# A change to a kernel

A Trainium2 kernel in raw Bass. Each change is traced through the code before it is run; then its result is given, and at the end why.

## The inputs

From the reference program:

~~~python
D_MODEL = 1024
BATCH = 1
SEQ = 256
DEPTH = 2
N_MIXERS = 2
N_CONV_LAYERS = (DEPTH + 1) // 2
N_MLA_LAYERS = DEPTH // 2
N_DENSE_LAYERS = (DEPTH + 1) // 2
N_MOE_LAYERS = DEPTH // 2
CONV_WIDTH = 3
N_HEADS = 8
QK_NOPE_DIM = 128
QK_ROPE_DIM = 64
QK_HEAD_DIM = QK_NOPE_DIM + QK_ROPE_DIM
V_HEAD_DIM = 128
Q_LORA_RANK = 384
KV_LORA_RANK = 256
ROPE_THETA = 10000.0
Q_BLOCK = 128
D_FF_DENSE = 2816
N_EXPERTS = 8
TOP_K = 2
D_FF_EXPERT = 2048
EPS = 1e-6
N_A_LAYERS = (DEPTH + N_MIXERS - 1) // N_MIXERS
N_B_LAYERS = DEPTH // N_MIXERS
ATTN_HEAD_DIM = 128
ATTN_HEADS = D_MODEL // ATTN_HEAD_DIM
MOBA_BLOCK = 256
MOBA_TOPK = 3
Q_CHUNK = 128
SSM_EXPAND = 2
SSM_D_INNER = SSM_EXPAND * D_MODEL
SSM_HEAD_DIM = 64
SSM_HEADS = SSM_D_INNER // SSM_HEAD_DIM
SSM_GROUPS = 8
SSM_HEADS_PER_GROUP = SSM_HEADS // SSM_GROUPS
SSM_STATE = 128
SSM_CONV = 4
SSM_CHUNK = 128
SSM_CONV_DIM = SSM_D_INNER + 2 * SSM_GROUPS * SSM_STATE
D_FF = 2816
_drawn_inputs = setup_inputs
def setup_inputs(seed=0):
    out = dict(first_inputs(seed))
    for name, value in second_inputs(seed + 1).items():
        if name != "x":
            out[name + "_2"] = value
    return out
def setup_inputs(seed=0):
    import zlib
    import numpy as np
    out = dict(_drawn_inputs(seed))
    spreads = {}
    factors = {'mla_q_a_norm': 8.0,
     'mla_kv_a_norm': 5.093,
     'mla_q_norm': 8.0,
     'mla_k_norm': 6.369,
     'attn_q_norm_2': 5.921,
     'attn_k_norm_2': 6.226,
     'ssm_conv_b_2': 3.164,
     'ffn2_norm_2': 5.463,
     'ssm_d_2': 2.784,
     'ssm_norm_2': 10.627}
    for name, (base, spread) in spreads.items():
        noise = np.random.default_rng([zlib.crc32(name.encode()), seed]).standard_normal(out[name].shape)
        drawn = base * np.exp(spread * noise) if base else spread * noise
        out[name] = __import__('jax').numpy.asarray(drawn.astype(out[name].dtype))
    for name, factor in factors.items():
        out[name] = (out[name] * factor).astype(out[name].dtype)
    return out
~~~

## The kernel

This version passes the check below. Parts that the changes do not touch are left out, as marked.

~~~python
import itertools
import numpy as np
import concourse.bass as bass
from concourse import mybir
from concourse.alu_op_type import AluOpType as ALU
from contextlib import ExitStack
F32 = mybir.dt.float32
F32R = mybir.dt.float32r
I32 = mybir.dt.int32
ACT = mybir.ActivationFunctionType
AX = mybir.AxisListType
P = 128
SEQ = 256
# ... lines 14 to 32 left out
SSM_HEADS = 32
SSM_HEAD = 64
GROUPS = 8
PER_GROUP = SSM_HEADS // GROUPS
# ... lines 37 to 42 left out
def program(nc, a, out):
    ctx = ExitStack()
    with ctx:
        def sb(name, shape, dt=F32):
            return ctx.enter_context(nc.sbuf_tensor(name, shape, dt))
        def sem(name):
            return ctx.enter_context(nc.semaphore(name))
# ... lines 50 to 61 left out
        hT_hi = sb("hT_hi", [P, 2 * SEQ], F32R)
# ... lines 63 to 80 left out
        ident_r = sb("ident_r", [P, P], F32R)
        later_r = sb("later_r", [P, P], F32R)
# ... lines 83 to 95 left out
        gu = ctx.enter_context(nc.psum_tensor("gu", [P, 2, 512], F32))
        tp = ctx.enter_context(nc.psum_tensor("tp", [P, 2, 512], F32))
        banks6 = [acc[:, 0], acc[:, 1], acc[:, 2], acc[:, 3], gu[:, 0], gu[:, 1]]
# ... lines 99 to 153 left out
        def norm_bank(f, b):
            return gu[:, b - 2] if f.m == 0 and b >= 2 else tp[:, (f.u0 + b) % 2]
# ... lines 156 to 196 left out
        ml_S, ml_T, ml_Pb = [gu[:, 1], tp[:, 0]], gu[:, 0], tp[:, 1]
# ... lines 198 to 213 left out
        mb_S, mb_T, mb_P = [gu[:, 1], tp[:, 0]], gu[:, 0], tp[:, 1]
# ... lines 215 to 238 left out
        for before, f, after in zip([None] + stages[:-1], stages, stages[1:] + [None]):
# ... lines 240 to 244 left out
        for f, after in zip(stages, stages[3:]):
# ... lines 246 to 277 left out
        pick = [v[:, 2 * P:4 * P] for v in (hT_hi, hT_lo)]
# ... lines 279 to 293 left out
        ssm_z = area(8192, 4096).rearrange("p (t n) -> p t n", t=NT)
        cv_x = [aux[:, 512 * n:512 * n + 512] for n in range(2)]
        si_x = [aux2[:, 0:512], area(12288, 512)]
        tri, ones = small2(128, 0), small2(128, 128)
        skip_bc, bias_bc, alog_bc, decay_rate = [small2(32, 256 + 32 * n) for n in range(4)]
        dt_tok, a_tok = small2(64, 384), small2(64, 448)
        dt_in, dt_abs, dt_exp, dt_z, dt_z2, dt_poly, neg_cum = [small(64, 64 * n) for n in range(7)]
        decay0, exp_cum1 = small(32, 448), small(32, 480)
        m_buf = [aux[:, 0:512], aux[:, 512:1024]]
        cb_buf = [aux[:, 1024:1152], aux[:, 1152:1280]]
        b_tok = aux[:, 1280:1408]
        xdt_buf = [area(12288, 256), area(12544, 256)]
        xdecay, state = aux2[:, 0:256], aux2[:, 256:512]
        ssm_const, ssm_rows, dt_ready, dt_e, a_ready, a_rate, cum_full, cum_neg, cum_exp = [sem(n) for n in (
            "ssm_const", "ssm_rows", "dt_ready", "dt_e", "a_ready", "a_rate", "cum_full", "cum_neg", "cum_exp")]
        dt_copied, dt_tokens = sem("dt_copied"), sem("dt_tokens")
        sx_copy, sx_conv, sx_silu, sz_silu = sem("sx_copy"), sem("sx_conv"), sem("sx_silu"), sem("sz_silu")
        sd_cb, sd_seg, sd_cbe, sd_exp, sd_x, sd_m, sd_y, sd_st, sd_read, sd_sq, sd_root, sd_tok = [sem(n) for n in (
            "sd_cb", "sd_seg", "sd_cbe", "sd_exp", "sd_x", "sd_m", "sd_y", "sd_st", "sd_read", "sd_sq", "sd_root", "sd_tok")]
        sq_junk, y_off = small(256, 0), sb("y_off", [P, 256])[:, :]
# ... lines 314 to 322 stand in the diff
        inv_freq = area(7168, 96)
        pos_int = area(7296, 4).bitcast(I32).rearrange("p (w t) -> p w t", w=2)
        pos_f = area(7312, 4).rearrange("p (w t) -> p w t", w=2)
        ang = area(7328, 3 * 192).rearrange("p (a n) -> p a n", a=3)
        MB_ORDER = [(0, 0), (1, 0), (0, 1), (1, 1), (2, 0), (2, 1)]
        MB_T = (46, 53, 60, 67, 79, 85, 91, 97)
        MB_V = (82, 87, 89, 93, 99, 101, 103, 109)
        def mb_before(table, at):
            return sum(g < at for g in table)
        def mb_bank(c, t):
            return gu[:, t] if c == 0 else acc[:, 2 * ((c + 1) % 2) + t]
        ML_AT = [0, 8, 16, 24, 32, 40, 46, 52, 60, 66, 72, 80, 88, 96]
        ML_SPLIT = (4, 12, 17, 28, 33, 38, 48, 56, 64, 70, 76, 84, 92, 100)
        ML_T = (54, 58, 62, 66, 71, 75, 79, 83)
        ML_R = (53, 60, 71, 77)
        ML_V = (65, 69, 73, 77, 82, 86, 90, 94)
        ML_P = tuple(g + 8 for g in ML_T)
        def ml_bank(c, t):
            return (acc[:, 2 + t], gu[:, t], acc[:, t], acc[:, 2 + t], acc[:, t], acc[:, 2 + t], acc[:, t], acc[:, 2 + t])[c]
        banks_pair = [acc[:, 0:2, :], acc[:, 2:4, :], gu[:, :, :]]
# ... lines 343 to 372 left out
        hT, hT_last = (hT_hi[:, :], hT_lo[:, :]), [v[:, 6:8, :].rearrange("p k n -> p (k n)") for v in A]
        hT_spare = [v[:, 2 * P:4 * P] for v in (hT_hi, hT_lo)]
# ... lines 375 to 418 left out
        def _(pool):
# ... lines 420 to 437 left out
            for name in ("mla_q_norm", "mla_k_norm", "attn_q_norm_2", "attn_k_norm_2"):
                n = a[name].shape[-1]
                pool.dma_start(gains[:, at:at + n], a[name].broadcast_to([P, n])).then_inc(gains_loaded, 16)
                at += n
            pool.dma_start(inv_freq[:, :], a["inv_freq"].broadcast_to([P, 96])).then_inc(pos_loaded, 16)
# ... lines 443 to 450 left out
            for f in stages_used:
# ... lines 452 to 462 left out
                if f.kind == "ssm":
                    pool.memset(tri, 1.0)
                    pool.memset(ones, 1.0)
                    pool.drain()
                    pool.affine_select(out=tri, in_=tri, compare_op=ALU.is_ge, fill=0.0, base=0, pattern=[[1, P]],
                                       channel_multiplier=-1).then_inc(ssm_const, 1)
                    for v, name in ((skip_bc, "ssm_d_2"), (bias_bc, "ssm_dt_bias_2"), (alog_bc, "ssm_a_log_2")):
                        pool.dma_start(v, a[name].broadcast_to([P, SSM_HEADS])).then_inc(ssm_rows, 16)
# ... lines 471 to 479 left out
                if f.kind == "norm" and f.after_next == "mla":
# ... lines 481 to 485 left out
                    for w in range(2):
                        g0 = (QK_NOPE + QK_ROPE) * w + QK_NOPE
                        g1, g2 = [gains[:, g0 + half * n:g0 + half * (n + 1)].unsqueeze(1).broadcast_to([P, NT, half])
# ... lines 489 to 493 left out
                if f.kind == "norm" and f.after_next == "moba":
# ... lines 495 to 497 left out
                    for w in range(2):
                        g0 = 2 * (QK_NOPE + QK_ROPE) + HEAD * w
                        g1, g2 = [gains[:, g0 + half * n:g0 + half * (n + 1)].unsqueeze(1).broadcast_to([P, NT, half])
# ... lines 501 to 535 left out
        def _(act):
            def split_hi(base, k, i, per):
# ... lines 538 to 541 left out
                act.activation(whi[:, n0 % SPLIT, 0:w], raw[:, n0 % RAW, 0:w], ACT.Copy).then_inc(slab_hi, 1)
# ... lines 543 to 552 left out
            def norm_hi(f, bs):
                v, g0 = f.gain
                for b in bs:
                    act.wait_ge(tp_full, f.u0 + b + 1)
                    for j in range(2):
                        r = act.activation(actA_hi[:, 2 * b + j, :], norm_bank(f, b)[:, j * SEQ:(j + 1) * SEQ],
                                           ACT.Copy, scale=col(v, g0 + 2 * b + j))
# ... lines 560 to 580 left out
            def ffn(f):
                C = f.C
                def t_hi(c, i, ex, to=hT):
                    act.wait_ge(tp_full, f.u0 + c + 1 + 2 * i + C * ex)
                    act.activation(to[0], tp[:, (f.u0 + c) % 2], ACT.Copy).then_inc(tp_hi, 1)
                def at(k, i, ex):
# ... lines 587 to 593 left out
                    if kind == "up_b":
                        act.wait_ge(gu_half, f.c0 + c + 1 + 2 * i + C * ex)
                        act.activation(silu_g[:, 0, :], gu[:, 0, 0:FC], ACT.Silu,
                                       scale=n_rstd[:, f.m - 1, 0:1]).then_inc(gu_silu, 1)
                        used(act, f.s0, k, i, C // 2 * ex)
                        act.activation(silu_g[:, 1, :], gu[:, 1, 0:FC], ACT.Silu,
# ... lines 600 to 607 left out
            def routed(f):
                C = f.C
                v, g0 = V_FFN, KT
                def operand(q, kt, odd, base=2):
# ... lines 612 to 614 left out
                    r = act.activation(o[:, kt * P:(kt + 1) * P], acc[in_pair(kt, odd, base)], ACT.Copy, scale=col(v, g0 + kt))
                    if kt % 2 and odd:
                        r.then_inc(xg_hi_done, 1)
                def odd_operand():
                    act.drain()
                    act.activation(xg_hi[1], xg_odd, ACT.Copy).then_inc(odd_hi_done, 1)
                def result(e):
                    act.activation(yg_hi, acc[:, 0:2, :], ACT.Copy).then_inc(yg_hi_done, 1)
                def last_result(n):
# ... lines 624 to 627 left out
                    act.activation(yg_hi[:, 512 * n:512 * n + 512], acc[:, n], ACT.Copy).then_inc(yg_hi_done, 1)
                def at(k, ex, first, last, pair):
# ... lines 630 to 637 left out
                    if kind == "up_b":
                        used(act, f.s0, k, 0, C // 2 * ex)
                        act.activation(silu_g[:, 0, :], gu[:, c % 2, 0:FC], ACT.Silu).then_inc(gu_silu, 2)
                    t = 0 if first and k == 2 else c + 1 if kind == "down" and k != 3 * C - 1 else None
                    if t is not None:
                        act.wait_ge(tp_full, f.u0 + t + 1 + C * ex)
                        bank = tp[:, (f.u0 + t) % 2]
                        if t == 1:
                            act.activation(put[pair[0]], bank[:, 2 * P:4 * P], ACT.Copy)
                        to = hT_spare if last and t == C - 1 else hT
                        act.activation(to[0][:, 0:2 * P], bank[:, 0:2 * P], ACT.Copy).then_inc(tp_hi, 1)
# ... lines 649 to 660 left out
            def mla(f):
                def positions_of(n):
                    return range(ML_AT[n], ML_AT[n] + (6 if n in (5, 6, 8, 9) else 8))
                def down_copied(c):
                    used(act, f.s0, 2 * c + 1)
                    bank, cs = ((gu, slice(Q_RANK, DOWN)), (acc, slice(0, Q_RANK)))[c]
                    for t in range(NT):
                        r = act.activation(mla_dn[:, t, cs], bank[:, t, 0:cs.stop - cs.start], ACT.Copy,
                                           scale=n_rstd[:, f.m - 1, t:t + 1])
                    r.then_inc(ml_down, 1)
                def latent_hi(b):
                    act.wait_ge(tp_full, f.u0 + b + 1)
                    for j in range(2 if b < 2 else 1):
                        kt = 6 + j if b == 0 else 2 * (b - 1) + j
                        v = col(V_KVA, j) if b == 0 else col(V_QA, kt)
                        r = act.activation((actB_hi if b == 0 else actA_hi)[:, kt, :],
                                           tp[:, (f.u0 + b) % 2, j * SEQ:(j + 1) * SEQ], ACT.Copy, scale=v)
# ... lines 678 to 687 left out
                def keys_copied(quad):
                    act.wait_ge(ml_keys, quad + 1)
                    act.wait_ge(lat_root, 1)
                    for t in range(NT):
                        r = act.activation(ml_k[quad][:, t].rearrange("p h n -> p (h n)"), ml_bank(4 * quad, t), ACT.Copy,
# ... lines 693 to 698 left out
                def values_copied(quad):
                    used(act, f.s0, 4 + 3 * quad)
                    for t in range(NT):
                        r = act.activation(ml_v[:, t, 512 * quad:512 * (quad + 1)], ml_bank(4 * quad + 1, t), ACT.Copy,
                                           scale=lat_rstd[:, 1, t:t + 1])
                    r.then_inc(ml_evac, 1)
                def queries_copied(pair):
# ... lines 706 to 709 left out
                    for t in range(NT):
                        r = act.activation(v[:, t], ml_bank(4 * quad + 2 + odd, t)[:, 0:384], ACT.Copy,
# ... lines 712 to 716 left out
                def turned_copied(pair):
# ... lines 718 to 720 left out
                    act.activation(ml_rT[pair % 2], ml_Pb, ACT.Copy).then_inc(ml_rstaged, 1)
                def staged(h):
# ... lines 723 to 725 left out
                    act.activation(ml_qkT[h % 2][:, 0:SEQ], ml_T[:, 0:SEQ], ACT.Copy, scale=ml_gains[:, 2:3])
                    act.activation(ml_qkT[h % 2][:, SEQ:], ml_T[:, SEQ:], ACT.Copy).then_inc(ml_staged, 1)
# ... lines 728 to 736 left out
                def probs_copied(h):
# ... lines 738 to 740 left out
                    act.activation(ml_pT[h % 3], ml_Pb[:, 0:384], ACT.Copy).then_inc(ml_probcopy, 1)
                def values_hi(h):
                    act.wait_ge(ml_values, h + 1)
                    act.activation(actB_hi[:, h, :], ml_T[:, 0:SEQ], ACT.Copy).then_inc(ml_ohi, 1)
# ... lines 745 to 794 left out
            def moba(f):
                def evacuated(c):
# ... lines 797 to 799 left out
                    for t in range(NT):
                        r = act.activation(qkv[:, t, cs], mb_bank(c, t), ACT.Copy, scale=n_rstd[:, f.m - 1, t:t + 1])
# ... lines 802 to 808 left out
                def staged(h):
# ... lines 810 to 812 left out
                    act.activation(mb_qkT[h % 2], mb_T, ACT.Copy).then_inc(mb_staged, 1)
# ... lines 814 to 822 left out
                def probs_copied(h):
# ... lines 824 to 826 left out
                    act.activation(mb_pT[h % 5], mb_P[:, 0:384], ACT.Copy).then_inc(mb_probcopy, 1)
                def values_hi(h):
                    act.wait_ge(mb_values, h + 1)
                    act.activation(actB_hi[:, h, :], mb_T[:, 0:SEQ], ACT.Copy).then_inc(mb_ohi, 1)
# ... lines 831 to 852 left out
            def ssm(f):
                def diagonal_hi(b):
                    v, g0 = V_MIX2, 8
                    act.wait_ge(tp_full, f.u0 + b + 1)
                    for j in range(2):
                        r = act.activation(actB_hi[:, 2 * b + j, :], tp[:, (f.u0 + b) % 2, j * SEQ:(j + 1) * SEQ],
                                           ACT.Copy, scale=col(v, g0 + 2 * b + j))
                    r.then_inc(tp_hi, 1)
                def z_silu(c):
                    used(act, f.s0, (1, 20, 22, 24)[c])
                    for t in range(NT):
                        r = act.activation(ssm_z[:, t, 512 * c:512 * (c + 1)], (gu[:, t], acc[:, 2 + t], acc[:, t], acc[:, 2 + t])[c],
                                           ACT.Silu, scale=n_rstd[:, f.m - 1, t:t + 1])
                    r.then_inc(sz_silu, 1)
                def silu_conv(p):
                    act.wait_ge(sx_conv, p + 1)
                    if 2 <= p < 8:
                        act.wait_ge(tp_full, f.u0 + 4 + p - 1)
                    for b in range(2):
                        o = si_x[p % 2][:, b * SEQ:(b + 1) * SEQ] if p < 8 else ssm_bc[:, 2 * (p - 8) + b, :]
# ... lines 873 to 885 stand in the diff
                    if n == 0:
                        act.wait_ge(sx_silu, 16)
                    for r in range(PER_GROUP):
                        h = PER_GROUP * g + r
                        i = act.activation(m_buf[n % 2][:, r * P:(r + 1) * P], gu[:, 1, r * P:(r + 1) * P], ACT.Exp,
                                           bias=neg_cum[:, SSM_HEADS * t + h:SSM_HEADS * t + h + 1])
                    i.then_inc(sd_exp, 1)
                def step_state(n):
                    act.wait_ge(sd_y, n + 1)
                    act.activation(state, gu[:, 0, 256:512], ACT.Copy).then_inc(sd_st, 1)
                def step_squares(n):
                    g, t = n // 2, n % 2
                    act.wait_ge(sd_read, n + 1)
                    act.activation(sq_junk, ssm_x[:, t, 256 * g:256 * (g + 1)], ACT.Square,
                                   accum_out=qk_ss[:, 0, 8 * t + g:8 * t + g + 1]).then_inc(sd_sq, 1)
                    act.drain()
                def group_hi(b):
                    act.wait_ge(tp_full, f.u0 + 12 + b + 1)
                    used(act, f.s0, 18 if b < 4 else 24)
                    hi_t = actB_hi if b < 4 else actA_hi
                    for j in range(2):
                        r = act.activation(hi_t[:, (2 * b + j) % KT, :], tp[:, 1, j * SEQ:(j + 1) * SEQ],
                                           ACT.Copy, scale=col(V_SNORM, 2 * b + j))
# ... lines 909 to 915 left out
                    diagonal_hi(b)
                act.wait_ge(norm_rstd, f.m)
                z_silu(0)
                ahead(f.s0, 2)
                act.wait_ge(ssm_rows, 48)
                act.activation(decay_rate, alog_bc, ACT.Exp).then_inc(a_rate, 1)
                used(act, f.s0, 2)
                act.activation(dt_heads, dt_psum, ACT.Copy).then_inc(dt_copied, 1)
                for p in range(16):
                    ahead(f.s0, p + 3)
                    used(act, f.s0, p + 3)
                    if p >= 2:
                        act.wait_ge(sx_silu, p - 1)
                    for b in range(2):
                        r = act.activation(cv_x[p % 2][:, b * SEQ:(b + 1) * SEQ], banks6[p % 3][:, b * SEQ:(b + 1) * SEQ],
                                           ACT.Copy, scale=col(V_SCONV, 32 * (TAPS - 1) + 2 * p + b))
                    r.then_inc(sx_copy, 1)
                    if p:
                        silu_conv(p - 1)
                    if p == 1:
                        act.wait_ge(dt_ready, 1)
# ... lines 937 to 943 stand in the diff
                            silu_conv(15)
                            act.wait_ge(cum_neg, 2)
                            act.activation(decay0, decay0, ACT.Exp)
                            act.activation(exp_cum1, exp_cum1, ACT.Exp).then_inc(cum_exp, 1)
                        if g in (168, 184, 200):
                            z_silu((g - 152) // 16)
                        for s in range(16):
                            if g == SD_F[s] + 1:
                                step_copied(s)
                                step_exp(s)
                            if s % 2 == 0 and g == SD_S[s] + 1:
                                step_state(s)
                            if g == SD_S[s] + 4:
                                step_squares(s)
                        for b in range(GROUPS):
                            if g == SD_Y[b] + 1:
                                group_hi(b)
                        if g % 8 == 4 and n < 32:
                            ahead(f.s0, n)
                norm_early(f.after)
                ahead(f.s0, 32)
            def tables():
                act.wait_ge(masks_ready, 2)
                act.activation(ident_r[:, :], ident[:, :], ACT.Copy)
                act.activation(later_r[:, :], aux2[:, 0:P], ACT.Copy)
                act.wait_ge(router_loaded, 16)
                act.activation(router_hi[:, :], router_w[:, :], ACT.Copy).then_inc(router_split, 1)
# ... lines 971 to 981 left out
            for f in stages_used[1:]:
# ... lines 983 to 986 left out
                elif f.kind == "router":
# ... lines 988 to 990 left out
                    act.activation(logits_T, acc[0:EXPERTS, 0, 0:SEQ], ACT.Copy).then_inc(router_copied, 1)
                    act.wait_ge(norm_rstd, f.m)
                    act.activation(rows_hi[:, 0, :], x[:, 0, :], ACT.Copy, scale=n_rstd[:, f.m - 1, 0:1]).then_inc(rows_hi_done, 1)
                    act.wait_ge(router_shift, 1)
                    act.activation(rt[1], rt[0], ACT.Exp).then_inc(router_exp, 1)
                    act.activation(rows_hi[:, 1, :], x[:, 1, :], ACT.Copy, scale=n_rstd[:, f.m - 1, 1:2]).then_inc(rows_hi_done, 1)
# ... lines 997 to 1002 left out
                elif f.kind == "conv_in":
                    for n in range(12):
                        ahead(f.s0, n)
                        g = n // 3
                        if n % 3 == 0:
                            used(act, f.s0, n)
                            act.activation(cT, banks6[n % 3], ACT.Copy).then_inc(conv_c, 1)
                        if n % 3 == 2:
                            act.wait_ge(conv_g, g + 1)
                            act.activation(actB_hi[:, 2 * g:2 * g + 2, :].rearrange("p b n -> p (b n)"), gT,
                                           ACT.Copy).then_inc(conv_hi, 1)
# ... lines 1014 to 1022 left out
        def _(dve):
# ... lines 1024 to 1080 left out
            def ffn(f):
# ... lines 1082 to 1086 left out
                def at(k, i, ex):
# ... lines 1088 to 1095 left out
                    if kind == "up_b":
                        for t in range(NT):
                            dve.wait_ge(gu_silu, 2 * (f.c0 + c) + 1 + t + 4 * i + 2 * C * ex)
                            dve.scalar_tensor_tensor(h_tok[:, t, :], gu[:, t, FC:2 * FC], n_rstd[:, f.m - 1, t:t + 1],
# ... lines 1100 to 1120 left out
            def mla(f):
# ... lines 1122 to 1131 left out
                def rotated(w, v, out, heads):
                    n = NT * heads * QK_ROPE
                    by_cos, by_sin = [z[:, 0:n].rearrange("p (t h n) -> p t h n", t=NT, h=heads) for z in (ml_cos_term, ml_sin_term)]
                    cos, sin = [z[w].unsqueeze(2).broadcast_to([P, NT, heads, QK_ROPE]) for z in (ml_cos, ml_sin)]
# ... lines 1136 to 1142 left out
                def rope_key():
                    dve.wait_ge(ml_down, 1)
                    rotated(1, mla_dn[:, :, LATENT:].unsqueeze(2), ml_key.unsqueeze(2), 1)
                def keys_summed(quad):
# ... lines 1147 to 1151 left out
                    dve.scalar_tensor_tensor(ss, ss, 1.0 / (QK_NOPE + QK_ROPE),
                                             rope_key_mean[:, :].unsqueeze(2).broadcast_to([P, NT, 4]), ALU.mult, ALU.add
                                             ).then_inc(ml_summed, 1)
                def keys_scaled(quad):
                    dve.wait_ge(ml_rstd, 3 * quad + 1)
                    rstd = qk_rstd[:, 1, 8 * quad:8 * quad + 8].rearrange("p (t h) -> p t h", t=NT).unsqueeze(3)
                    dve.tensor_tensor(ml_k[quad], ml_k[quad], rstd.broadcast_to([P, NT, 4, HEAD]), ALU.mult)
                    dve.tensor_tensor(ml_key_rope[quad], ml_key.unsqueeze(2).broadcast_to([P, NT, 4, QK_ROPE]),
                                      rstd.broadcast_to([P, NT, 4, QK_ROPE]), ALU.mult).then_inc(ml_ready, 1)
# ... lines 1161 to 1238 left out
            def moba(f):
# ... lines 1240 to 1247 left out
                def times_cos(w, quad):
                    v, (by_cos, _) = terms(w, quad)
                    dve.drain()
                    dve.tensor_tensor(by_cos, v, mb_cos[w].unsqueeze(2).broadcast_to([P, NT, 4, HEAD]), ALU.mult)
                def times_sin(w, quad):
                    v, (_, by_sin) = terms(w, quad)
                    sin = mb_sin[w].unsqueeze(2).broadcast_to([P, NT, 4, HEAD])
# ... lines 1255 to 1263 left out
                def keys_scaled(quad):
# ... lines 1265 to 1267 left out
                    dve.tensor_tensor(v, v, qk_rstd[:, 1, 8 * quad:8 * quad + 8].rearrange(
                        "p (t h) -> p t h", t=NT).unsqueeze(3).broadcast_to([P, NT, 4, HEAD]), ALU.mult).then_inc(mb_ready, 1)
# ... lines 1270 to 1349 left out
            def routed(f):
# ... lines 1351 to 1374 left out
                def at(k, ex, first, last, pair):
# ... lines 1376 to 1384 left out
                    if kind == "up_b":
                        dve.wait_ge(gu_silu, 2 * (f.c0 + c + 1) + 2 * C * ex)
                        dve.tensor_tensor(h_tok[:, 0, :], gu[:, c % 2, FC:2 * FC], silu_g[:, 0, :], ALU.mult).then_inc(gu_read, 2)
# ... lines 1388 to 1415 left out
            def router(f):
                def row(v):
                    return v.unsqueeze(2).broadcast_to([P, NT, EXPERTS])
# ... lines 1419 to 1478 left out
            def step_sizes_biased():
# ... lines 1480 to 1482 left out
                dve.tensor_tensor(v, dt_turned.rearrange("p (t h) -> p t h", t=NT), bias_bc.unsqueeze(1).broadcast_to([P, NT, SSM_HEADS]), ALU.add)
# ... lines 1484 to 1493 left out
                dve.tensor_tensor(dt_z, dt_exp, dt_z2, ALU.mult)
                dve.drain()
                dve.tensor_tensor(dt_z2, dt_z, dt_z, ALU.mult)
                dve.drain()
                dve.tensor_scalar(dt_poly, dt_z2, 2.0 / 19, 2.0 / 17, ALU.mult, ALU.add)
            def step_sizes_series(powers):
                for k in powers:
                    dve.drain()
                    dve.tensor_tensor(dt_poly, dt_poly, dt_z2, ALU.mult)
                    dve.drain()
                    dve.tensor_scalar(dt_poly, dt_poly, 2.0 / k, None, ALU.add)
            def step_sizes_done():
                dve.drain()
                dve.tensor_tensor(dt_poly, dt_poly, dt_z, ALU.mult)
                dve.tensor_scalar(dt_in, dt_in, 0.0, None, ALU.max)
                dve.drain()
                dve.tensor_tensor(dt_tok, dt_in, dt_poly, ALU.add)
                dve.wait_ge(a_rate, 1)
                dve.tensor_scalar(decay_rate, decay_rate, -1.0, None, ALU.mult)
                dve.drain()
# ... lines 1514 to 1519 stand in the diff
                dve.drain()
                dve.tensor_copy(a_twice, a.unsqueeze(2).broadcast_to([P, NT, 2, SSM_HEADS])).then_inc(a_ready, 1)
            def ssm(f):
                heads = "p (h n) -> p h n"
                def per_head(v):
                    return v.unsqueeze(2).broadcast_to([P, PER_GROUP, SSM_HEAD])
                def diagonal_lo(b):
                    v, g0 = V_MIX2, 8
                    dve.wait_ge(tp_hi, f.h0 + b + 1)
                    for j in range(2):
                        r = dve.scalar_tensor_tensor(actB_lo[:, 2 * b + j, :], tp[:, (f.u0 + b) % 2, j * SEQ:(j + 1) * SEQ],
                                                     col(v, g0 + 2 * b + j),
                                                     actB_hi[:, 2 * b + j, :].bitcast(F32), ALU.mult, ALU.subtract)
                    r.then_inc(tp_read, 1)
                def x_tokens(p):
                    dve.wait_ge(tp_full, f.u0 + 4 + p + 1)
                    dve.tensor_copy(ssm_x[:, :, 256 * p:256 * (p + 1)], tp[:, (f.u0 + p) % 2].rearrange("p (t n) -> p t n", t=NT)
                                    ).then_inc(tp_read, 1)
                def step_x(n):
                    g, t = n // 2, n % 2
                    hs = slice(PER_GROUP * g, PER_GROUP * (g + 1))
                    ts = slice(SSM_HEADS * t + PER_GROUP * g, SSM_HEADS * t + PER_GROUP * (g + 1))
                    xs = ssm_x[:, t, 256 * g:256 * (g + 1)].rearrange(heads, h=PER_GROUP)
                    if n == 0:
                        dve.wait_ge(cum_exp, 1)
                    if n >= 2:
                        dve.wait_ge(sd_y, n - 1)
                    r = dve.tensor_tensor(xdt_buf[n % 2].rearrange(heads, h=PER_GROUP), xs, per_head(dt_tok[:, ts]), ALU.mult)
                    if t == 0:
                        dve.drain()
                        r = dve.tensor_tensor(xdecay.rearrange(heads, h=PER_GROUP), xdt_buf[n % 2].rearrange(heads, h=PER_GROUP),
                                              per_head(decay0[:, hs]), ALU.mult)
# ... lines 1552 to 1561 stand in the diff
                    xs = ssm_x[:, t, 256 * g:256 * (g + 1)]
                    dve.wait_ge(sd_y, n + 1)
                    dve.drain()
                    r = dve.tensor_tensor(xs, xs, tp[:, 0, 0:256], ALU.add)
                    if t:
                        r = dve.tensor_tensor(y_off.rearrange(heads, h=PER_GROUP),
                                              tp[:, 0, 256:512].rearrange(heads, h=PER_GROUP), per_head(exp_cum1[:, hs]), ALU.mult)
                    r.then_inc(sd_free, 1)
                    dve.drain()
                    if t:
                        dve.tensor_tensor(xs, xs, y_off, ALU.add)
                        dve.drain()
                    dve.wait_ge(sz_silu, g // 2 + 1)
                    dve.tensor_tensor(xs, xs, ssm_z[:, t, 256 * g:256 * (g + 1)], ALU.mult).then_inc(sd_read, 1)
                def group_scaled(b):
                    dve.wait_ge(sd_root, b + 1)
                    for t in range(NT):
                        v = ssm_x[:, t, 256 * b:256 * (b + 1)]
                        r = dve.tensor_scalar(v, v, qk_rstd[:, 0, 8 * t + b:8 * t + b + 1], None, ALU.mult)
                    r.then_inc(sd_tok, 1)
                def group_lo(b):
# ... lines 1583 to 1597 left out
                r.then_inc(ssm_diag, 1)
# ... lines 1599 to 1602 left out
                for p in range(16):
# ... lines 1604 to 1626 left out
                    elif p == 9:
                        dve.wait_ge(cum_full, 1)
                        dve.tensor_scalar(neg_cum, gu[:, 1, 0:64], -1.0, None, ALU.mult)
                        dve.tensor_copy(exp_cum1, gu[:, 1, 32:64])
                        dve.drain()
                        dve.tensor_tensor(decay0, gu[:, 1, 64:96], neg_cum[:, 0:32], ALU.add).then_inc(cum_neg, 2)
                        dve.wait_ge(cum_hi, 1)
                        lows = cum_rows[SSM_HEADS:2 * SSM_HEADS]
                        dve.tensor_tensor(lows, cum_T[SSM_HEADS:2 * SSM_HEADS], lows.bitcast(F32), ALU.subtract
                                          ).then_inc(cum_ready, 1)
# ... lines 1637 to 1750 left out
        def _(pe):
# ... lines 1752 to 1757 left out
            def idle_products(bank, n):
                for _ in range(n):
                    pe.matmul(bank.rearrange("p (a n) -> p a n", a=4), zero_r[:, :],
                              zero_r[:, :].unsqueeze(1).broadcast_to([P, 4, P]), start=True, stop=True)
            def norm_T(f, bs):
                for b in bs:
# ... lines 1764 to 1766 left out
                    if not f.deferred:
                        if b == 0 and f.m:
                            idle_products(gu[:, 0], 18)
# ... lines 1770 to 1796 left out
            def rows_slab(f, n, aT_hi, aT_lo, kts, width, banks, start, stop, first=False, between=None):
                sl = (f.s0 + n) % SPLIT
                w = [z[:, sl, 0:len(kts) * width].rearrange("p (k n) -> p k n", n=width) for z in (whi, wlo)]
                for j, kt in enumerate(kts):
# ... lines 1801 to 1804 left out
                    for t in range(NT):
                        ts = slice(t * P, (t + 1) * P)
                        r = three(banks[t][:, 0:width], aT_hi[:, kt, ts], aT_lo[:, kt, ts], w[0][:, j], w[1][:, j],
# ... lines 1808 to 1838 left out
            def ffn(f):
# ... lines 1840 to 1848 left out
                def at(k, i, ex):
# ... lines 1850 to 1878 left out
                    def up(t, kt):
                        ts = slice(t * P, (t + 1) * P)
                        return three(gu[:, t], actA_hi[:, k0 + kt, ts], actA_lo[:, k0 + kt, ts], w[0][:, kt], w[1][:, kt],
# ... lines 1882 to 1904 left out
                    if k == 1:
                        if f.gates is None:
                            pe.wait_ge(x_ready, f.x0)
                        for b in range(4 if f.gates is None else 0):
                            pe.matmul(acc[:, b].rearrange("p (a n) -> p a n", a=4), zero_r[:, :],
                                      zero_r[:, :].unsqueeze(1).broadcast_to([P, 4, P]), start=True, stop=False)
                positions(pe, f, at)
            def mla(f):
# ... lines 1913 to 1942 left out
                def scores(h):
# ... lines 1944 to 1949 left out
                    for t in range(NT):
# ... lines 1951 to 1953 left out
                        r = pe.matmul(ml_S[h % 2][:, 2 * t * P:(2 * t + 1) * P], later_r[:, :], ident_r[:, :], start=False, stop=True)
# ... lines 1955 to 1992 left out
                def down(n):
# ... lines 1994 to 1997 left out
                    for j in range(4):
# ... lines 1999 to 2003 left out
                        for t in range(NT):
                            ts = slice(t * P, (t + 1) * P)
                            r = three((gu, acc)[n // 2][:, t, 0:width], actA_hi[:, kt, ts], actA_lo[:, kt, ts], w[0][:, j], w[1][:, j],
# ... lines 2007 to 2011 left out
                def keys_values(n):
                    quad, sl = n // 7, (f.s0 + n) % SPLIT
                    w = [z[:, sl].rearrange("p (k n) -> p k n", k=2) for z in (whi, wlo)]
                    for part in range(2):
# ... lines 2016 to 2019 left out
                        for j in range(2):
                            for t in range(NT):
                                ts, cs = slice(t * P, (t + 1) * P), slice(512 * part, 512 * (part + 1))
                                r = three(ml_bank(4 * quad + part, t), actB_hi[:, 6 + j, ts], actB_lo[:, 6 + j, ts],
# ... lines 2024 to 2031 left out
                def queries(n):
# ... lines 2033 to 2035 left out
                    for kt in range(3):
                        for t in range(NT):
                            ts = slice(t * P, (t + 1) * P)
                            r = three(ml_bank(4 * (pair // 2) + 2 + pair % 2, t)[:, 0:384], actA_hi[:, kt, ts], actA_lo[:, kt, ts],
# ... lines 2040 to 2043 left out
                def out_part(n, half):
# ... lines 2045 to 2047 left out
                    for j in range(2):
                        kt = 2 * (n - 10) + j
                        for t in range(NT):
                            ts = slice(t * P, (t + 1) * P)
                            r = three(acc[:, 2 * half + t], actB_hi[:, kt, ts], actB_lo[:, kt, ts], w[0][:, j, ns], w[1][:, j, ns],
# ... lines 2053 to 2075 left out
            def moba(f):
# ... lines 2077 to 2090 left out
                def scores(h):
# ... lines 2092 to 2095 left out
                    for t in range(NT):
                        pe.matmul(mb_S[h % 2][:, t * P:(2 * t + 1) * P], qkT[:, t * P:(t + 1) * P], qkT[:, SEQ:SEQ + (t + 1) * P],
                                  start=True, stop=False)
                        r = pe.matmul(mb_S[h % 2][:, 2 * t * P:(2 * t + 1) * P], later_r[:, :], ident_r[:, :], start=False, stop=True)
# ... lines 2100 to 2126 left out
                def projected(n):
# ... lines 2128 to 2133 left out
                    for j in range(4):
# ... lines 2135 to 2139 left out
                        for t in range(NT):
                            ts = slice(t * P, (t + 1) * P)
                            r = three(mb_bank(c, t), actA_hi[:, kt, ts], actA_lo[:, kt, ts], w[0][:, j], w[1][:, j],
# ... lines 2143 to 2146 left out
                def out_part(n, half, beats=False):
# ... lines 2148 to 2150 left out
                    for j in range(2):
                        kt = 2 * (n - 12) + j
                        for t in range(NT):
                            ts = slice(t * P, (t + 1) * P)
                            r = three(acc[:, 2 * half + t], actB_hi[:, kt, ts], actB_lo[:, kt, ts], w[0][:, j, ns], w[1][:, j, ns],
# ... lines 2156 to 2182 left out
            def router(f):
# ... lines 2184 to 2203 left out
                idle_products(gu[:, 0], 22)
# ... lines 2205 to 2211 left out
                idle_products(gu[:, 0], 16)
# ... lines 2213 to 2228 left out
            def routed(f):
                C = f.C
                def rows_back(odd, o, t, cs):
                    ts = slice(t * P, (t + 1) * P)
                    pe.matmul(o, put[odd][:, ts], yg_hi[:, cs], start=True, stop=False)
                    return pe.matmul(o, put[odd][:, ts], yg_lo[:, cs], start=False, stop=True)
# ... lines 2235 to 2252 left out
                def at(k, ex, first, last, pair):
# ... lines 2254 to 2287 left out
                    else:
# ... lines 2289 to 2292 left out
                        for kt in range(4):
                            ks = slice((k0 + kt) * P, (k0 + kt + 1) * P)
                            r = three(gu[:, c % 2], xg_hi[parity][:, ks], xg_lo[parity][:, ks], w[0][:, kt], w[1][:, kt],
# ... lines 2296 to 2305 left out
                idle_products(gu[:, 0], 12)
# ... lines 2307 to 2313 left out
            def ssm(f):
                def diagonal_T(b):
                    u = f.u0 + b
                    pe.wait_ge(tp_read, u - 1)
                    pe.wait_ge(ssm_diag, 1)
                    for j in range(2):
                        for t in range(NT):
                            r = pe.matmul(tp[:, u % 2, (2 * j + t) * P:(2 * j + t + 1) * P],
                                          x[:, t, (2 * b + j) * P:(2 * b + j + 1) * P], rstd_diag[:, t], start=True, stop=True)
                    r.then_inc(tp_full, 1)
                def x_tokens(p):
                    u = f.u0 + 4 + p
                    pe.wait_ge(sx_silu, p + 1)
                    pe.wait_ge(tp_read, u - 1)
                    for t in range(NT):
                        for b in range(2):
                            r = pe.transpose(tp[:, u % 2, (2 * t + b) * P:(2 * t + b + 1) * P],
                                             si_x[p % 2][:, b * SEQ + t * P:b * SEQ + (t + 1) * P], ident[:, :])
                    r.then_inc(tp_full, 1)
                def first(n):
                    g, t = n // 2, n % 2
                    ts = slice(t * P, (t + 1) * P)
                    pe.wait_ge(sx_silu, 13 + g // 2)
                    if n == 0:
                        pe.wait_ge(cum_ready, 1)
                        pe.wait_ge(cum_neg, 2)
                    else:
# ... lines 2341 to 2357 stand in the diff
                    pe.wait_ge(sd_x, n + 1)
                    pe.wait_ge(sd_m, n + 1)
                    if n:
                        pe.wait_ge(sd_free, n)
                    else:
                        pe.wait_ge(tp_read, f.u0 + 12)
                    for r in range(PER_GROUP):
                        hs = slice(r * SSM_HEAD, (r + 1) * SSM_HEAD)
# ... lines 2366 to 2371 stand in the diff
                        pe.wait_ge(sd_st, g + 1)
                        i = pe.matmul(tp[:, 0, 256:512], ssm_bc[:, 8 + g, P:2 * P], state, start=True, stop=True)
                    i.then_inc(sd_y, 1)
                def group_T(b):
                    pe.wait_ge(sd_tok, b + 1)
                    pe.wait_ge(tp_read, f.u0 + 12 + b)
                    for j in range(2):
                        for t in range(NT):
                            r = pe.transpose(tp[:, 1, (2 * j + t) * P:(2 * j + t + 1) * P],
                                             ssm_x[:, t, (2 * b + j) * P:(2 * b + j + 1) * P], ident[:, :])
                    r.then_inc(tp_full, 1)
                def ssd_steps(g):
                    for s in range(16):
                        if g == SD_F[s]:
                            first(s)
                        if g == SD_S[s]:
                            second(s)
                    for b in range(GROUPS):
                        if g == SD_Y[b]:
                            group_T(b)
                def rows(n, act, kts, banks, start, stop, step):
                    sl = (f.s0 + n) % SPLIT
                    w = [z[:, sl].rearrange("p (k n) -> p k n", n=512) for z in (whi, wlo)]
                    for j, kt in enumerate(kts):
# ... lines 2396 to 2399 left out
                        for t in range(NT):
                            ts = slice(t * P, (t + 1) * P)
                            r = three(banks[t], act[0][:, kt, ts], act[1][:, kt, ts], w[0][:, j], w[1][:, j],
# ... lines 2403 to 2414 left out
                for n in range(2):
                    wait_slab(f.s0, n)
                    rows(n, A, halves[n], [gu[:, 0], gu[:, 1]], n == 0, n == 1, diagonal_steps)
                wait_slab(f.s0, 2)
                pe.wait_ge(x_ready, f.x0)
                w = [z[:, (f.s0 + 2) % SPLIT, 0:KT * SSM_HEADS] for z in (whi, wlo)]
                for kt in range(KT):
                    hs = slice(kt * SSM_HEADS, (kt + 1) * SSM_HEADS)
# ... lines 2423 to 2425 left out
                for p in range(16):
# ... lines 2427 to 2430 left out
                    if p == 0:
                        pe.wait_ge(dt_copied, 1)
                        for t in range(NT):
                            r = pe.transpose(dt_turned[:, t * SSM_HEADS:(t + 1) * SSM_HEADS], dt_heads[:, t * P:(t + 1) * P],
                                             ident[0:SSM_HEADS, 0:SSM_HEADS])
# ... lines 2436 to 2438 left out
                    if p == 7:
# ... lines 2440 to 2442 left out
                        for t in range(NT):
                            pe.matmul(gu[:, 1, 32 * t:32 * (t + 1)], tri, a_tok[:, 32 * t:32 * (t + 1)], start=True, stop=True)
                        pe.matmul(gu[:, 1, 64:96], ones, a_tok[:, 0:32], start=True, stop=True)
                        for t in range(NT):
                            r = pe.matmul(cum_T[:, t * P:(t + 1) * P], a_twice[:, t].rearrange("p c h -> p (c h)"), tri,
# ... lines 2448 to 2464 left out
            idle_products(gu[:, 0], 22)
# ... lines 2466 to 2519 left out
def slabs(v):
# ... lines 2521 to 2567 left out
    rows(ssm[:, 3 * D_INNER:], SSM_HEADS, all_k)
# ... lines 2569 to 2599 left out
~~~

## The check

Each version is built for the chip and then run in the instruction-level simulator with its race detector on. The run must end, and the outputs must be finite and agree with the reference within bounds. A version can fail by a data race, a semaphore race, a deadlock, NaN or inf, wrong values, a read of memory that it has not written, or a refusal by the build. The simulator fills memory that was never written with NaN and refuses most reads of bytes that still belong to an earlier tile. The race detector takes semaphore waits and drains, with what follows from them, as order. Queue order serves between TensorE's matmuls and transposes, except in the row-tile case below; on another engine it does not order a compute instruction's write after an earlier compute instruction's read, whatever the distance. It also counts as data races, when nothing orders them, two engines on one PSUM bank and 32-partition quadrant, reads included; two matmuls from different row tiles of one tiling mode into one bank and quadrant; and two Pool instructions in which different Q7 cores both read or both write the same 16 partitions, the cores being counted from each operand's start partition. A wait on an engine's compute instruction covers its earlier compute instructions. Most reads of SBUF or PSUM bytes last written under another tensor's name are refused, padding included.

## Change 1, to the kernel above

~~~diff
--- before.py
+++ after.py
@@ -314,9 +314,9 @@
         dt_heads = y_off[0:SSM_HEADS]
         dt_psum, dt_turned = acc[0:SSM_HEADS, 3, 0:SEQ], acc[:, 3, SEQ:SEQ + 2 * SSM_HEADS]
         a_twice = aux[:, 1024:1152].rearrange("p (t c h) -> p t c h", t=NT, c=2)
-        cum_T, cum_rows = gu[0:2 * SSM_HEADS, 0, 0:SEQ], hT_hi[0:2 * SSM_HEADS, 0:SEQ]
-        head_of = hT_hi[0:2 * SSM_HEADS, SEQ:SEQ + SSM_HEADS]
-        ssm_diag, cum_hi, cum_ready, sd_free = [sem(n) for n in ("ssm_diag", "cum_hi", "cum_ready", "sd_free")]
+        cum_T, cum_rows = gu[0:2 * SSM_HEADS, 0, 0:SEQ], hT_hi[:, 0:SEQ]
+        head_of = hT_hi[:, SEQ:SEQ + SSM_HEADS]
+        ssm_diag, cum_hi, cum_ready, sd_free, sd_bt = [sem(n) for n in ("ssm_diag", "cum_hi", "cum_ready", "sd_free", "sd_bt")]
         SD_F = [153] + [161 + 32 * n // 7 for n in range(15)]
         SD_S = [163] + [g + 7 for g in SD_F[1:]]
         SD_Y = [SD_S[2 * n + 1] + 10 for n in range(GROUPS)]
@@ -873,13 +873,12 @@
                         r = act.activation(o, cv_x[p % 2][:, b * SEQ:(b + 1) * SEQ], ACT.Silu, bias=col(V_SBIAS, 2 * p + b))
                     r.then_inc(sx_silu, 1)
                 def step_copied(n):
-                    act.wait_ge(sd_cb, n + 1)
                     if n >= 2:
                         act.wait_ge(sd_m, n - 1)
                         act.wait_ge(sd_y, n - 1)
                     if n % 2 == 0:
-                        act.activation(b_tok, gu[:, 0, P:2 * P], ACT.Copy)
-                    act.activation(cb_buf[n % 2], gu[:, 0, 0:P], ACT.Copy).then_inc(sd_cbe, 1)
+                        act.wait_ge(sd_cb, n + 1)
+                        act.activation(b_tok, gu[:, 0, P:2 * P], ACT.Copy).then_inc(sd_bt, 1)
                 def step_exp(n):
                     g, t = n // 2, n % 2
                     act.wait_ge(sd_seg, n + 1)
@@ -937,7 +936,7 @@
                         act.activation(dt_exp, dt_abs, ACT.Exp, scale=-1.0).then_inc(dt_e, 1)
                     if p == 8:
                         act.wait_ge(cum_full, 1)
-                        act.activation(cum_rows, cum_T, ACT.Copy).then_inc(cum_hi, 1)
+                        act.activation(cum_rows[0:2 * SSM_HEADS], cum_T, ACT.Copy).then_inc(cum_hi, 1)
                 for n in range(19, 33):
                     for g in range(8 * n, 8 * n + 8):
                         if g == 152:
@@ -1514,6 +1513,7 @@
                 a = a_tok.rearrange("p (t h) -> p t h", t=NT)
                 dve.tensor_tensor(a, dt_tok.rearrange("p (t h) -> p t h", t=NT),
                                   decay_rate.unsqueeze(1).broadcast_to([P, NT, SSM_HEADS]), ALU.mult)
+                dve.memset(hT_hi[2 * SSM_HEADS:P, 0:SEQ + SSM_HEADS].bitcast(F32), 0.0)
                 for c in range(2):
                     dve.tensor_copy(head_of[SSM_HEADS * c:SSM_HEADS * (c + 1)],
                                     ident[SSM_HEADS * c:SSM_HEADS * (c + 1), SSM_HEADS * c:SSM_HEADS * (c + 1)])
@@ -1552,10 +1552,13 @@
                     r.then_inc(sd_x, 1)
                     dve.tensor_tensor(xs, xs, per_head(skip_bc[:, hs]), ALU.mult)
                 def step_m(n):
-                    dve.wait_ge(sd_cbe, n + 1)
+                    dve.wait_ge(sd_cb, n + 1)
+                    dve.tensor_tensor(cb_buf[n % 2], gu[:, 0, 0:P], tri, ALU.mult).then_inc(sd_cbe, 1)
+                    dve.drain()
                     dve.wait_ge(sd_exp, n + 1)
                     m = m_buf[n % 2].rearrange(heads, h=PER_GROUP)
-                    dve.tensor_tensor(m, m, cb_buf[n % 2].unsqueeze(1).broadcast_to([P, PER_GROUP, P]), ALU.mult).then_inc(sd_m, 1)
+                    dve.scalar_tensor_tensor(m, m, 1.0, cb_buf[n % 2].unsqueeze(1).broadcast_to([P, PER_GROUP, P]),
+                                             ALU.min, ALU.mult).then_inc(sd_m, 1)
                 def step_combined(n):
                     g, t = n // 2, n % 2
                     hs = slice(PER_GROUP * g, PER_GROUP * (g + 1))
@@ -2341,17 +2344,16 @@
                         pe.wait_ge(sd_cbe, n)
                         pe.wait_ge(sd_exp, n)
                         if t == 0:
+                            pe.wait_ge(sd_bt, g)
                             pe.wait_ge(sd_st, g)
                     r = pe.matmul(gu[:, 0, 0:P], ssm_bc[:, g, ts], ssm_bc[:, 8 + g, ts], start=True, stop=True)
                     if t == 0:
                         r = pe.transpose(gu[:, 0, P:2 * P], ssm_bc[:, g, ts], ident[:, :])
                     r.then_inc(sd_cb, 1)
-                    pe.matmul(gu[:, 1].rearrange("p (a n) -> p a n", a=PER_GROUP), ident_r[:, :],
-                              later_r[:, :].unsqueeze(1).broadcast_to([P, PER_GROUP, P]), start=True, stop=False)
                     for r in range(PER_GROUP):
                         h = PER_GROUP * g + r
-                        i = pe.matmul(gu[:, 1, r * P:(r + 1) * P], head_of[:, h:h + 1].broadcast_to([2 * SSM_HEADS, P]),
-                                      cum_rows[:, ts], start=False, stop=r == PER_GROUP - 1)
+                        i = pe.matmul(gu[:, 1, r * P:(r + 1) * P], head_of[:, h:h + 1].broadcast_to([P, P]),
+                                      cum_rows[:, ts], start=True, stop=True)
                     i.then_inc(sd_seg, 1)
                 def second(n):
                     g, t = n // 2, n % 2
@@ -2366,6 +2368,7 @@
                         i = pe.matmul(tp[:, 0, hs], m_buf[n % 2][:, r * P:(r + 1) * P], xdt_buf[n % 2][:, hs],
                                       start=True, stop=True)
                     if t == 0:
+                        pe.wait_ge(sd_bt, g + 1)
                         pe.wait_ge(sd_cbe, n + 2)
                         i = pe.matmul(gu[:, 0, 256:512], b_tok, xdecay, start=True, stop=True)
                     else:
~~~

### Trace

1. The hunks in order.
 - Views: `cum_rows` and `head_of` grow from 64 to 128 partitions of `hT_hi` (columns 0:256 and 256:288). New semaphore `sd_bt`.
 - `step_copied`: the ACT copy of `gu[:, 0, 0:P]` into `cb_buf` goes. The `b_tok` copy stays for even n, now waiting on `sd_cb` itself and incrementing `sd_bt`.
 - ACT at p == 8: the output becomes `cum_rows[0:64]`.
 - DVE: a memset of `hT_hi[64:128, 0:288]` before the `head_of` copies.
 - `step_m`: DVE reads `gu[:, 0, 0:P]`, multiplies by `tri` into `cb_buf`, increments `sd_cbe`, drains, then takes min with 1 and multiplies.
 - `first`: a wait on `sd_bt`; the `later_r` product goes; four matmuls have K = 128 and `start=True, stop=True`.
 - `second`: a wait on `sd_bt` for even n.

2. Views and memset. Are rows 64..127 written before PE reads them? `dve.memset(hT_hi[2 * SSM_HEADS:P, 0:SEQ + SSM_HEADS].bitcast(F32), 0.0)` covers 64 partitions and 288 columns, exactly the added part of both views. ACT writes rows 0:64 of `cum_rows`, DVE corrects `lows` in rows 32:64, and the copies fill `head_of` rows 0:64. `first(0)` waits `cum_ready`, raised by a later DVE instruction, which covers the memset. The added rows contribute 0 times 0. Earlier readers of `hT_hi` lie in stages whose lines are left out.

3. Removed mask. The old code added `later_r` in PSUM before the four matmuls. Now each matmul starts its own 128 columns of bank `gu[:, 1]`. By the Trainium skill's PSUM page, `first_mm` clears bits and not data, so the other three slices keep their values and nothing accumulates. PE's reuse of the bank is behind `pe.wait_ge(sd_exp, n)`.

4. Is the mask restored with the right orientation? `gu[:, 0, 0:P]` is [s, t] = B_s·C_t. `tri` is kept where column − partition ≥ 0, so t ≥ s, which is the causal half. For t < s the exponent cum_t − cum_s is positive, and exp may be large or even overflow; min with 1.0 bounds it at 1 and the zero in `cb_buf` removes it. For t ≥ s the exponent is at most 0, apart from rounding, so min changes essentially nothing. How large the unmasked exponent gets depends on `ssm_a_log_2` and `dt`, whose draws are not printed. The final product is finite either way.

5. Is `tri` ready for DVE? Pool writes it with `ssm_const`; PE uses it for the products behind `cum_full`, and DVE waits `cum_full` at p == 9, before any `step_m`. PE's wait on `ssm_const` is in left-out lines, but the cumulative products already require it. The operands are legal: one PSUM input, one SBUF input, SBUF output.

6. `cb_buf` reuse on DVE. `step_m(2)` writes `cb_buf[0]`, read by the final product of `step_m(0)`. Between them stands the `dve.drain()` of `step_m(1)`, so write after read is ordered. The read after write inside one step has its own drain. `m_buf` keeps `sd_m` n − 1 and `sd_y` n − 1 on ACT before `step_exp(n)`.

7. Does moving `sd_cbe` to DVE close a cycle? `second(0)` waits `sd_cbe >= 2`, so DVE must reach `step_m(1)` before `step_combined(0)`, which waits `sd_y >= 1`. `SD_F` runs 153, 161, 165, 170, ..., 225 and `SD_S` 163, 168, 172, 177, ..., 232. `first(n+1)` stands before `second(n)` in PE throughout: 161 before 163, 170 before 172, 225 before 227. The DVE call positions are left out; with `step_m` near `SD_F` and `step_combined` near `SD_S` there is no cycle. The printed lines show none.

8. `sd_bt` counts. `step_copied` raises it at n = 0, 2, ..., 14, so to 8. `first(2)` needs 1, `first(14)` needs 7; `second(0)` needs 1 and `second(14)` needs 8. These are all met by the copy of the same or previous group.

9. Bank `gu[:, 0]`, one 2 KiB bank. Its users are now PE (`first`, `second`), ACT (`b_tok`, `state`) and DVE (`cb_buf`). Is the ACT `b_tok` read ordered with the DVE read? For n = 0, ACT does `act.wait_ge(sd_cb, 1)` and reads columns 128:256. DVE does `dve.wait_ge(sd_cb, 1)` and reads columns 0:128. Both are released by the same PE increment. DVE's `dve.wait_ge(sd_exp, n + 1)`, which would follow ACT's copy, stands after its read of the bank. ACT does not wait on `sd_cbe`. `sd_bt` has waits only on PE; the diff adds none on DVE.

10. Middle and last trips. At n = 6 ACT additionally waits `sd_m >= 5` and `sd_y >= 5`, which concern step 4, then `sd_cb >= 7`; DVE waits `sd_cb >= 7`. At n = 14 both wait `sd_cb >= 15`. Neither read is ordered with the other on these even steps. All 128 partitions are touched by both, so all four quadrants coincide. The Trainium skill's PSUM page says two engines on one bank and quadrant collide even for ScalarE read with VectorE read at disjoint columns, and the check counts reads included. Formerly ACT made both reads in its own queue, so the pair did not exist.

11. Other pairs on this bank. `state` at even n reads after `sd_y`, and `second(n)` came after `sd_cbe` n + 2, so DVE's read of step n + 1 is past; DVE's read of step n + 2 follows `first(n+2)`, which waits `sd_st`. `first(1)` writes after `sd_cbe` 1 and `sd_exp` 1, and the latter covers `b_tok`. These are ordered.

12. Weighing. The mask algebra, the added rows and the counts hold. The pair in steps 9 and 10 is unordered on the even steps traced there: ACT's `b_tok` copy and DVE's `cb_buf` product on bank `gu[:, 0]`. An overflowing exponential is possible but is bounded by min, so it ranks below. The forecast is a data race by PSUM bank conflict.

Verdict before the run: it fails with a data race (chance of passing: 6 in 100).

### Result

The version produced NaN or inf.

~~~text
NonfiniteError: dt.float32@gu_set+512:[[1024, 128], [1, 128]]_acted has 2044 nonfinite elements, 12.4755859375%
~~~

## Trying a fix

The message names the activated form of `gu` at element 512: bank `gu[:, 1]`, columns 0:128, on 128 partitions. 2044 of 128 × 128 = 16384 elements is 12.4755859375%. That is the slice r = 0 in `step_exp`, where ACT.Exp adds `neg_cum`. Without the `later_r` product, positive exponents for t < s overflow; step 4 relies on a min that DVE takes only afterwards. The repair must bound the exponent before Exp. Restoring `later_r` would give up the change's aim. ACT can instead form relu(cum_s - cum_t), drain, and take Exp with scale -1.0, given positive sums in place of `neg_cum`; `decay0` then subtracts them. Separately, the unordered reads of bank `gu[:, 0]` in steps 9 and 10 need DVE to wait on `sd_bt`.

~~~diff
--- before.py
+++ after.py
@@ -298,5 +298,5 @@
         skip_bc, bias_bc, alog_bc, decay_rate = [small2(32, 256 + 32 * n) for n in range(4)]
         dt_tok, a_tok = small2(64, 384), small2(64, 448)
-        dt_in, dt_abs, dt_exp, dt_z, dt_z2, dt_poly, neg_cum = [small(64, 64 * n) for n in range(7)]
+        dt_in, dt_abs, dt_exp, dt_z, dt_z2, dt_poly, cum_tok = [small(64, 64 * n) for n in range(7)]
         decay0, exp_cum1 = small(32, 448), small(32, 480)
         m_buf = [aux[:, 0:512], aux[:, 512:1024]]
@@ -887,7 +887,8 @@
                     for r in range(PER_GROUP):
                         h = PER_GROUP * g + r
-                        i = act.activation(m_buf[n % 2][:, r * P:(r + 1) * P], gu[:, 1, r * P:(r + 1) * P], ACT.Exp,
-                                           bias=neg_cum[:, SSM_HEADS * t + h:SSM_HEADS * t + h + 1])
-                    i.then_inc(sd_exp, 1)
+                        act.activation(m_buf[n % 2][:, r * P:(r + 1) * P], gu[:, 1, r * P:(r + 1) * P], ACT.Relu,
+                                       scale=-1.0, bias=cum_tok[:, SSM_HEADS * t + h:SSM_HEADS * t + h + 1])
+                    act.drain()
+                    act.activation(m_buf[n % 2], m_buf[n % 2], ACT.Exp, scale=-1.0).then_inc(sd_exp, 1)
                 def step_state(n):
                     act.wait_ge(sd_y, n + 1)
@@ -1554,4 +1555,5 @@
                 def step_m(n):
                     dve.wait_ge(sd_cb, n + 1)
+                    dve.wait_ge(sd_bt, n // 2 + 1)
                     dve.tensor_tensor(cb_buf[n % 2], gu[:, 0, 0:P], tri, ALU.mult).then_inc(sd_cbe, 1)
                     dve.drain()
@@ -1630,8 +1632,8 @@
                     elif p == 9:
                         dve.wait_ge(cum_full, 1)
-                        dve.tensor_scalar(neg_cum, gu[:, 1, 0:64], -1.0, None, ALU.mult)
+                        dve.tensor_copy(cum_tok, gu[:, 1, 0:64])
                         dve.tensor_copy(exp_cum1, gu[:, 1, 32:64])
                         dve.drain()
-                        dve.tensor_tensor(decay0, gu[:, 1, 64:96], neg_cum[:, 0:32], ALU.add).then_inc(cum_neg, 2)
+                        dve.tensor_tensor(decay0, gu[:, 1, 64:96], cum_tok[:, 0:32], ALU.subtract).then_inc(cum_neg, 2)
                         dve.wait_ge(cum_hi, 1)
                         lows = cum_rows[SSM_HEADS:2 * SSM_HEADS]
~~~

Exp now sees only -relu(cum_s - cum_t), so its result lies in 0 to 1, and `tri` still removes t < s. The drain orders the in-place Exp after the four Relu writes, and `sd_exp` still covers the PSUM reads. `sd_bt` reaches n // 2 + 1 before `step_exp(n)`, which DVE awaited already. Remaining risks are a left-out use of `neg_cum` and a hidden race over `tri` or the added rows of `hT_hi`. Chance of passing: 82 in 100.

The patched version deadlocked.

~~~text
DeadlockException: Deadlock detected!
simulate(): machine quiescent with 23 timeline(s) still parked — deadlock:
  Core 0: DVE waits for PE, PE waits for DVE.
  The program has branches, so an instruction said to be still to come may never run.
  Core 0: DVE is stuck at I-6170 (Drain, just before kernel.py:1570): sd_y (Sem223) is 0 and must be >= 1. PE I-15094 (Matmult, kernel.py:2375) would add 1, but PE is stuck at it; 15 
~~~

### A second try, on top of the first

The run passed the nonfinite exponential and stopped at a second fault that it had hidden. DVE (I-6170, near kernel.py:1570) wants `sd_y` at 1, the wait of `step_combined(0)`. PE I-15094 at kernel.py:2375 is the `b_tok`, `xdecay` matmul of `second(0)`; its last wait is `sd_cbe` at 2. The change moved that increment into DVE's `step_m(1)`, which DVE therefore reaches only after `step_combined(0)`: a cycle that step 7 excluded by assumption. The message is cut after "15". The count must come from an engine that reaches step n + 1 without `sd_y` n + 1, as ACT does at `SD_F[1] + 1`. Merely dropping the wait would leave `first(n)` tied to DVE's left-out order. So ACT copies the bank again, and DVE keeps the masking, in SBUF. DVE's `sd_bt` wait is then needless.

~~~diff
--- before.py
+++ after.py
@@ -877,7 +877,8 @@
                         act.wait_ge(sd_m, n - 1)
                         act.wait_ge(sd_y, n - 1)
+                    act.wait_ge(sd_cb, n + 1)
                     if n % 2 == 0:
-                        act.wait_ge(sd_cb, n + 1)
                         act.activation(b_tok, gu[:, 0, P:2 * P], ACT.Copy).then_inc(sd_bt, 1)
+                    act.activation(cb_buf[n % 2], gu[:, 0, 0:P], ACT.Copy).then_inc(sd_cbe, 1)
                 def step_exp(n):
                     g, t = n // 2, n % 2
@@ -1554,7 +1555,6 @@
                     dve.tensor_tensor(xs, xs, per_head(skip_bc[:, hs]), ALU.mult)
                 def step_m(n):
-                    dve.wait_ge(sd_cb, n + 1)
-                    dve.wait_ge(sd_bt, n // 2 + 1)
-                    dve.tensor_tensor(cb_buf[n % 2], gu[:, 0, 0:P], tri, ALU.mult).then_inc(sd_cbe, 1)
+                    dve.wait_ge(sd_cbe, n + 1)
+                    dve.tensor_tensor(cb_buf[n % 2], cb_buf[n % 2], tri, ALU.mult)
                     dve.drain()
                     dve.wait_ge(sd_exp, n + 1)
~~~

`sd_cbe` again follows only ACT's copy, as in the passing kernel, so `second(0)` can go on without `step_m(1)`. ACT alone reads bank `gu[:, 0]`, which also removes the pair of steps 9 and 10. DVE masks `cb_buf` in place, drained before use, and ACT refills that buffer at n + 2 only after a later `sd_m`. A race over `tri` or the `hT_hi` rows, hidden so far, remains the main risk. Chance of passing: 85 in 100.

The patched version passed the check.

The run bears out both cures together: the exponent is bounded before `ACT.Exp`, and `sd_cbe` is no longer raised in `step_m`; the patched version was not run on a chip. What goes is the move of the bank copy to DVE; the `later_r` product stays out. ACT does a Relu pass and a drain more. `sd_bt` adds nothing to `sd_cbe`, and `ALU.min` with 1.0 is redundant. The "positive sums" of the first try are the sums without the change of sign; as the rates are negative, their values are not positive.

## Why change 1 failed

The check refused the nonfinite result of an ACT instruction, which is not an output, so a bound taken after the exponential comes too late. Before the change, the `later_r` product in PSUM masked t < s ahead of `ACT.Exp`. The decay rates are negative, so that half, 8128 entries, has positive exponents; fp32 exp overflows above about 88.7.

The second fault follows another rule: a count that one engine awaits must not be raised behind a wait that only that engine's same or later instructions can meet. Formerly ACT raised `sd_cbe` to 2 in `step_copied(1)` at g = 162, before its own wait for `sd_y` 1 in `step_state(0)` at g = 164.

On a chip, min and the zero in `cb_buf` would probably remove an inf, so harm from the overflow is unclear.

The trace in hindsight. Step 4 found the place and dismissed it: "min with 1.0 bounds it at 1" and "The final product is finite either way". It assumed that only the product counts, while the check's list names "NaN or inf" without limiting it to the outputs. Step 12 repeated this and ranked the overflow below. The size of the exponent follows from draws not printed, but the clamp itself shows that values above 1 were expected.

Step 7 named the two calls that mattered, `step_m(1)` and `step_combined(0)`, and then supposed their order on DVE from `SD_F` and `SD_S`. The first try's run contradicts that supposition. The DVE call positions are in left-out lines, so that `step_m(1)` stands behind `step_combined(0)` is inferred from the deadlock message, not read from the code.

The bank conflict of steps 9 and 10 is not what either message reports; by the printed lines the ACT `b_tok` read and the DVE read of `gu[:, 0, 0:P]` are unordered in change 1, and the PSUM page says such reads collide on trn2. No run shows whether the checker would have reported it. The patched version does not have it: ACT makes both reads again.

To carry over. When a mask added before an exponential is replaced by a clamp or a zero factor after it, check whether the unmasked exponent can overflow where the exponential itself is written, since this check refuses inf in intermediate results. When a semaphore's increment moves to another engine, check what that engine awaits before it gets there.
